# A change to a kernel

A Trainium2 kernel in Tile. Each change is traced through the code before it is run; then its result is given, and at the end why.

## The inputs

From the reference program:

~~~python
D_MODEL = 1024
BATCH = 1
SEQ = 1024
DEPTH = 1
GRID_W = 64
CTX_LEN = 256
MLSTM_HEADS = 4
MLSTM_DH = 128
MLSTM_W = MLSTM_HEADS * MLSTM_DH
MLSTM_CHUNK = 64
QK_CONV = 3
N_GATES = 4 * MLSTM_HEADS
ATTN_HEADS = 8
KV_HEADS = 2
ATTN_DH = 64
ATTN_W = ATTN_HEADS * ATTN_DH
KV_W = KV_HEADS * ATTN_DH
GQA_GROUP = ATTN_HEADS // KV_HEADS
WINDOW = 128
ATTN_BLOCK = 128
ROPE_BASE = 10000.0
ROPE_AXIS_PAIRS = ATTN_DH // 4
MIX_W = MLSTM_W + ATTN_W
IN_SPLITS = (2 * MLSTM_W, 3 * MLSTM_W, 4 * MLSTM_W, 4 * MLSTM_W + N_GATES,
             4 * MLSTM_W + N_GATES + ATTN_W, 4 * MLSTM_W + N_GATES + ATTN_W + KV_W)
IN_COLS = 4 * MLSTM_W + N_GATES + ATTN_W + 2 * KV_W
D_FF = 2816
FFN_CONV = 3
EPS = 1e-6
kernel_name = 'hymba_mlstm_swa_convglu_dit'
_drawn_inputs = setup_inputs
def setup_inputs(seed: int = 0) -> dict:
    key = jax.random.key(seed)
    ks = jax.random.split(key, 20)
    nrm = lambda k, shape, s: jax.random.normal(k, shape, jnp.float32) * s
    f_bias = jnp.linspace(3.0, 6.0, MLSTM_HEADS, dtype=jnp.float32)
    zero_h = jnp.zeros((MLSTM_HEADS,), jnp.float32)
    gate_base = jnp.stack([zero_h, f_bias, zero_h, f_bias]).reshape(-1)
    return {
        'x': nrm(ks[0], (BATCH, SEQ, D_MODEL), 1.0),
        'c': nrm(ks[1], (BATCH, D_MODEL), 1.0),
        'ctx': nrm(ks[2], (BATCH, CTX_LEN, D_MODEL), 1.0),
        'c_ctx': nrm(ks[3], (D_MODEL,), 1.0),
        'w_ada': nrm(ks[4], (DEPTH, D_MODEL, 6 * D_MODEL), 0.5 * D_MODEL ** -0.5),
        'b_ada': nrm(ks[5], (DEPTH, 6 * D_MODEL), 0.02),
        'norm_mix': 1.0 + nrm(ks[6], (DEPTH, D_MODEL), 0.02),
        'norm_ffn': 1.0 + nrm(ks[7], (DEPTH, D_MODEL), 0.02),
        'w_in': nrm(ks[8], (DEPTH, D_MODEL, IN_COLS), D_MODEL ** -0.5),
        'gate_b': gate_base[None, :] + nrm(ks[9], (DEPTH, N_GATES), 0.1),
        'qk_conv_w': nrm(ks[10], (DEPTH, QK_CONV, 2 * MLSTM_W), QK_CONV ** -0.5),
        'qk_conv_b': nrm(ks[11], (DEPTH, 2 * MLSTM_W), 0.02),
        'mlstm_norm': 1.0 + nrm(ks[12], (DEPTH, MLSTM_W), 0.02),
        'attn_sink': nrm(ks[13], (DEPTH, ATTN_HEADS), 0.5),
        'w_out': nrm(ks[14], (DEPTH, MIX_W, D_MODEL), MIX_W ** -0.5),
        'w_up': nrm(ks[15], (DEPTH, D_MODEL, 2 * D_FF), D_MODEL ** -0.5),
        'ffn_conv_w': nrm(ks[16], (DEPTH, FFN_CONV, D_FF), FFN_CONV ** -0.5),
        'ffn_conv_b': nrm(ks[17], (DEPTH, D_FF), 0.02),
        'w_down': nrm(ks[18], (DEPTH, D_FF, D_MODEL), D_FF ** -0.5),
        'final_norm': 1.0 + nrm(ks[19], (D_MODEL,), 0.02),
    }
def setup_inputs(seed=0):
    import zlib
    import numpy as np
    out = dict(_drawn_inputs(seed))
    spreads = {}
    factors = {'ctx': 3.172,
     'norm_mix': 8.0,
     'norm_ffn': 8.0,
     'qk_conv_b': 173.944,
     'mlstm_norm': 32.398,
     'attn_sink': 8.0,
     'ffn_conv_b': 23.414,
     'final_norm': 22.655}
    for name, (base, spread) in spreads.items():
        noise = np.random.default_rng([zlib.crc32(name.encode()), seed]).standard_normal(out[name].shape)
        drawn = base * np.exp(spread * noise) if base else spread * noise
        out[name] = jnp.asarray(drawn.astype(out[name].dtype))
    for name, factor in factors.items():
        out[name] = (out[name] * factor).astype(out[name].dtype)
    return out
~~~

## The kernel

This version passes the check below. Parts that the changes do not touch are left out, as marked.

~~~python
from contextlib import ExitStack
import numpy as np
import concourse.bass as bass
import concourse.tile as tile
from concourse import mybir
F32 = mybir.dt.float32
F32R = mybir.dt.float32r
BF16 = mybir.dt.bfloat16
AF = mybir.ActivationFunctionType
ALU = mybir.AluOpType
AX = mybir.AxisListType
PSUM = bass.MemoryType.PSUM
DRAM = bass.MemoryType.DRAM
P = 128
D = 1024
KT = D // P
# ... lines 17 to 19 left out
NC = CTX // P
# ... lines 21 to 31 left out
XW = 272
# ... lines 33 to 36 left out
GC = (-1, 1, 3, 5)
NA = 1
LAG = 2
LW3 = 12
FN = 7
TN = 7
SA = 2
LW = 5
WBS = (4, 4, 5, 6)
HB = 5
XB = 6
CUT = 4
MV = ((1, 3), (1, 3), (1, 3))
DB = 2
RB1 = 1
RB = 4
AHEAD = 4
SP = {}
_o = 0
for _n, _w in (("c", 2 * KT), ("bsh_a", KT), ("bsc_a", KT), ("nmix", KT), ("b2", 32), ("nffn", KT),
               ("qkc", 32), ("ffc", 4 * NF)):
    SP[_n] = (_o, _o + _w)
    _o += _w
NSP = _o
RW = {}
_o = 0
for _n, _w in (("gain", 512), ("gate_b", 16), ("sink", 8), ("fnorm", 1024)):
    RW[_n] = (_o, _o + _w)
    _o += _w
NRW = _o
def build(tc, I, out, dbg=None):
    nc = tc.nc
    dbg = dbg or {}
    V, S, G, T = nc.vector, nc.scalar, nc.gpsimd, nc.tensor
    top = ExitStack()
    cp = top.enter_context(tc.tile_pool(name="cp", bufs=1))
    ident = cp.tile([P, P], F32, name="ident")
    identr = cp.tile([P, P], F32R, name="identr")
    identb = cp.tile([P, P], BF16, name="identb")
    ones = cp.tile([P, P], F32, name="ones")
    amask = cp.tile([P, 2, P], BF16, name="amask")
    nsink = cp.tile([P, AH], F32, name="nsink")
    sp = cp.tile([P, NSP], F32, name="sp")
    ada2 = cp.tile([P, 32], F32, name="ada2")
    scc = cp.tile([P, KT], F32, name="scc")
    eps_t = cp.tile([P, 1], F32, name="eps_t")
    cp.tile([P, 24], F32, name="pad")
    def spc(n, i=0, w=1):
        a = SP[n][0] + i
        return sp[:, a:a + w]
    def rwc(n, i=0, w=None):
        a, b = RW[n]
        return rw[:, a + i:(b if w is None else a + i + w)]
    nc.sync.dma_start(sp[:], I["sp"])
    nc.sync.dma_start(ident[:], I["cst"][:, 0])
    def dump(name, ap):
        if name in dbg:
            nc.sync.dma_start(dbg[name], ap)
    kvp = top.enter_context(tc.tile_pool(name="kvp", bufs=1, space=DRAM))
    kv_d = kvp.tile([NCH, P, 2 * P], F32, name="kv_d")
    q_d = kvp.tile([NL, P, AH, P], F32, name="q_d")
    row_d = kvp.tile([32, P], F32, name="row_d")
    m_d = kvp.tile([H * NCH, 2, P], F32, name="m_d")
    x2_d = [kvp.tile([P, D], F32, name=f"x2_d{b}") for b in range(NL)]
    act_d = {(n, j): kvp.tile([P, 512], F32, name=f"act_{n}_{j}") for n in ("a11", "a12", "a22", "s1", "s2", "s3", "s4")
             for j in range(KD)}
    rstk = ExitStack()
    rp = rstk.enter_context(tc.tile_pool(name="rp", bufs=1, side="right"))
    ym = rp.tile([P, NL, 512], F32, name="ym")
    p1 = ExitStack()
    hps = [p1.enter_context(tc.tile_pool(name=f"hp{n}", bufs=1)) for n in range(2)]
    hl_ = lambda n: [hps[n].tile([P, KT, 512], F32R, name=f"hl{n}{i}", tag=f"hl{n}{i}") for i in range(2)]
    hl = [hl_(0)]
    cstk = ExitStack()
    sr = cstk.enter_context(tc.tile_pool(name="sr", bufs=2, side="right"))
    hcp = cstk.enter_context(tc.tile_pool(name="hcp", bufs=1, side="right"))
    hc = [hcp.tile([P, KT, CTX], F32R, name=f"hc{i}") for i in range(2)]
    def hsl(part, kt, c):
        if c < NC:
            return hc[part][:, kt, c * P:(c + 1) * P]
# ... lines 117 to 123 stand in the diff
        raws = {}
        def load(q):
            raws[q] = rawf() if rawf else sr.tile([P, 4, XW], F32, name="wr", tag="wr")
            nc.sync.dma_start(raws[q][:, :, :w], src[:, 4 * q:4 * q + 4, :])
        def cut(q):
            ks, raw = slice(4 * q, 4 * q + 4), raws[q]
            S.copy(hi[:, ks, :w], raw[:, :, :w])
            V.tensor_tensor(out=lo[:, ks, :w], in0=raw[:, :, :w], in1=hi[:, ks, :w].bitcast(F32), op=ALU.subtract)
        if split:
            for q in range(2):
# ... lines 134 to 140 stand in the diff
            if hi is None:
                hi, lo = room()
# ... lines 143 to 148 stand in the diff
    pk = pkk.enter_context(tc.tile_pool(name="pk", bufs=1, space=PSUM))
    pl = plk.enter_context(tc.tile_pool(name="pl", bufs=4, space=PSUM))
    xp = p1.enter_context(tc.tile_pool(name="xp", bufs=2))
    gates = xp.tile([P, NCH, 16], F32, name="gates", bufs=1)
    tri = xp.tile([P, 2, P], F32, name="tri", bufs=1)
    rw = xp.tile([P, 536], F32, name="rw", bufs=1)
    rope = xp.tile([P, 2, NL, ADH], F32, name="rope", bufs=1)
    p0 = ExitStack()
    xt = p0.enter_context(tc.tile_pool(name="xt", bufs=1))
    xin = p0.enter_context(tc.tile_pool(name="xin", bufs=XB))
    xT = xt.tile([P, KT, NCH * P], F32, name="xT")
    ssum = xt.tile([P, NCH], F32, name="ssum")
    rstd = xt.tile([P, NCH], F32, name="rstd")
    sc = xt.tile([P, 2 * KT], F32, name="sc")
    arow = ym[:, 1]
    scp = ym[:, 2, 0:32 * KT].rearrange("p (k j) -> p k j", k=KT)
    sel = xt.tile([P, 2], F32, name="sel")
    modG = xt.tile([P, KT, 2], F32, name="modG")
    modS = xt.tile([P, KT, 2], F32, name="modS")
    V.memset(eps_t[:], EPS)
    V.memset(ones[:], 1.0)
    V.tensor_scalar(out=spc("qkc", 0, 32), in0=spc("qkc", 0, 32), scalar1=0.5, scalar2=None, op0=ALU.mult)
    S.activation(sc[:], spc("c", 0, 2 * KT), AF.Silu)
    V.memset(scp, 0.0)
    V.tensor_copy(scp[:, :, 0:2], sc[:].rearrange("p (k j) -> p k j", j=2))
    V.tensor_reduce(out=sel[:], in_=ident[:].rearrange("p (g v) -> p v g", g=4)[:, 0:2], axis=AX.X, op=ALU.add)
    V.tensor_copy(scc[:], sc[:].rearrange("p (k j) -> p k j", j=2)[:, :, 0])
    xis, pts = {}, {}
    def x_load(c):
        xis[c] = xin.tile([P, D], F32, name="xi", tag="xi")
        src = I["ctx"][c * P:(c + 1) * P, :] if c < NC else I["x"][(c - NC) * P:(c - NC + 1) * P, :]
        nc.sync.dma_start(xis[c][:], src)
    def x_norm(c):
        xi = xis[c]
        S.activation(ym[:, 0].bitcast(BF16), xi[:], AF.Square, accum_out=ssum[:, c:c + 1])
        S.activation(rstd[:, c:c + 1], ssum[:, c:c + 1], AF.Sqrt, bias=eps_t[:], scale=1.0 / D)
        V.reciprocal(rstd[:, c:c + 1], rstd[:, c:c + 1])
        V.tensor_scalar(out=xi[:], in0=xi[:], scalar1=rstd[:, c:c + 1], scalar2=None, op0=ALU.mult)
    def x_trans(c, qs=range(2)):
        xi = xis[c]
        for q in qs:
            pts[c, q] = pl.tile([P, 4, P], F32, name="pt", tag="l")
            for k in range(4):
                kt = 4 * q + k
                T.transpose(pts[c, q][:, k, :], xi[:, kt * P:(kt + 1) * P], ident[:])
    def x_evac(c, qs=range(2)):
        for q in qs:
            e = (S.copy, V.tensor_copy)[q]
            e(xT[:, 4 * q:4 * q + 4, c * P:(c + 1) * P], pts.pop((c, q))[:])
    def bc(ap, n):
        return ap.unsqueeze(2).broadcast_to([ap.shape[0], ap.shape[1], n])
    pas = {}
    def ada_load(n, q, cut=1):
        if n == 3:
            wt = st.tile([P, KT, XW], F32R, name="wt", tag=("wh", "wl")[q])
            wa = wt[:].rearrange("p a b -> p (a b)")[:, 0:2048].bitcast(F32).rearrange("p (k f) -> p k f", k=4)
        else:
            if q == 0:
                was[n] = hps[1].tile([P, KT, 512], F32, name="wa", tag=("hl10", "hl11")[n == 2])
            wa = was[n][:, 4 * q:4 * q + 4]
        w = 4 // cut
        for i in range(cut):
            r0 = 512 * q + P * w * i
            nc.sync.dma_start(
                wa[:, w * i:w * i + w], I["w_ada"][r0:r0 + P * w, 512 * n:512 * n + 512].rearrange("(k p) f -> p k f", p=P))
        wps[n, q] = wa
    def ada_mm(n, q):
        if q == 0:
            if n in (0, 1):
                pas[-1] = pk.tile([P, SEQ], F32, name="pa", tag="pp")
            pas[n] = pas[-1][:, 512 * (n // 2):512 * (n // 2) + 512]
        pa, wa = pas[n], wps.pop((n, q))
        for k in range(4):
            T.matmul(pa[32 * k:32 * k + 32], scp[:, 4 * q + k], wa[:, k, :], start=q == 0, stop=q == 1)
        if q == 1:
            S.copy(arow, pa)
    was, wps = {}, {}
    def ada_vec(n):
        pm = pas[n][:, 0:8]
        for j in range(4):
            T.matmul(pm[:, 2 * j:2 * j + 2], arow[:, j * P:(j + 1) * P], sel[:], start=True, stop=True)
        half, dst = n % 2, (modS, modG)[n // 2]
        k4 = slice(4 * half, 4 * half + 4)
        V.tensor_tensor(out=dst[:, k4], in0=pm[:, 0:8].rearrange("p (j c) -> p j c", j=4),
                        in1=bc(spc(("bsh_a", "bsc_a")[n // 2], 4 * half, 4), 2), op=ALU.add)
        if n >= 2:
            V.scalar_tensor_tensor(out=dst[:, k4], in0=dst[:, k4], scalar=1.0, in1=bc(spc("nmix", 4 * half, 4), 2),
                                   op0=ALU.add, op1=ALU.mult)
    hn = [0]
    def modulate(half, grp, ks=range(4)):
        t0, w, j, dst = ((0, 256, 1, hc), (256, 512, 0, hl[0]), (768, 512, 0, hl[-1]))[grp]
        hhs = {}
        kts = [4 * half + k for k in ks]
        kts.sort(key=lambda kt: kt % 4 not in MV[grp])
        for kt in kts:
            hhs[kt] = ym[:, 3 + hn[0] % HB, :w]
            hn[0] += 1
            eng = V if kt % 4 in MV[grp] else G
            eng.tensor_scalar(out=hhs[kt], in0=xT[:, kt, t0:t0 + w], scalar1=modG[:, kt, j:j + 1],
                              scalar2=modS[:, kt, j:j + 1], op0=ALU.mult, op1=ALU.add)
        for kt in kts:
            S.activation(dst[0][:, kt, 0:w], xT[:, kt, t0:t0 + w], AF.Identity, bias=modS[:, kt, j:j + 1],
                         scale=modG[:, kt, j:j + 1])
            V.tensor_tensor(out=dst[1][:, kt, 0:w], in0=hhs[kt],
                            in1=dst[0][:, kt, 0:w].bitcast(F32), op=ALU.subtract)
    def mm3(ps, st_hi, st_lo, mv_hi, mv_lo, first, last):
        T.matmul(ps, st_hi, mv_hi, start=first, stop=False)
        T.matmul(ps, st_hi, mv_lo, start=False, stop=False)
# ... lines 257 to 263 stand in the diff
            else:
                pool, tag = (pl, "l") if 2 <= c < 6 else (pd, "d")
# ... lines 266 to 272 stand in the diff
        kv = xp.tile([P, 2 * P], F32, name="kv", tag="kv", bufs=3)
        if c < NC:
            S.copy(kv[:], px[:, 16:XW])
        else:
            S.copy(kv[:, P:], px[:, 16 + P:XW])
            kr = xp.tile([P, P], F32, name="kr", tag="kr")
            S.copy(kr[:], px[:, 16:16 + P])
            ta = xp.tile([P, 2, P], F32, name="ta", tag="ta", bufs=1)
            for i in range(2):
                G.tensor_tensor(out=ta[:, i].rearrange("p (h e) -> p h e", h=KVH),
                                in0=kr[:].rearrange("p (h e) -> p h e", h=KVH),
                                in1=rope[:, i, c - NC].unsqueeze(1).broadcast_to([P, KVH, ADH]), op=ALU.mult)
            tv = ta[:].rearrange("p i (a s j) -> p i a s j", s=2, j=16)
            kvv = kv[:, :P].rearrange("p (a s j) -> p a s j", s=2, j=16)
# ... lines 287 to 300 stand in the diff
            x_norm(2); x_trans(1); x_evac(1)
            x_load(7)
            x_norm(3); x_trans(2); x_evac(2)
            x_load(8)
# ... lines 305 to 328 stand in the diff
            x_evac(6)
            x_norm(8)
            ada_mm(1, 0)
            x_trans(7); x_evac(7)
            x_norm(9)
            ada_mm(1, 1)
            x_trans(8); x_evac(8)
            wXf((1,))
            wkq = load_split(I["w_h"][0, 0], 256, split=False)
            nc.sync.dma_start(tri[:], I["cst"][:, 1:3])
            px_mm(4, K0)
            ada_vec(1)
            hl.append(hl_(1))
            x_trans(9, (0,)); x_evac(9, (0,))
            ada_mm(3, 0)
            x_trans(9, (1,)); x_evac(9, (1,))
            px_mm(5, K0)
            modulate(0, 2)
            ada_mm(3, 1)
            ada_vec(3)
            px_mm(6, K0)
            modulate(1, 0)
            px_mm(7, K0)
            px_mm(0, K1)
            px_mm(1, K1)
            modulate(1, 1)
            px_out(0)
            px_mm(2, K1)
            px_out(1)
            px_mm(3, K1)
            modulate(1, 2, (0, 1))
            px_out(2)
            px_mm(4, K1)
            modulate(1, 2, (2, 3))
            px_out(3)
            px_mm(5, K1)
            wkq = wkq()
            px_out(4)
            px_mm(6, K1)
            px_out(5)
            px_mm(7, K1)
# ... lines 370 to 380 stand in the diff
        V.tensor_scalar(out=nsink[:], in0=rwc("sink"), scalar1=-1.0, scalar2=None, op0=ALU.mult)
        px_out(9)
    p0.close()
    mstk = ExitStack()
    gp = mstk.enter_context(tc.tile_pool(name="gp", bufs=1))
    qk = mstk.enter_context(tc.tile_pool(name="qk", bufs=2))
    tp = mstk.enter_context(tc.tile_pool(name="tp", bufs=2))
    astk = ExitStack()
    ap2 = astk.enter_context(tc.tile_pool(name="ap2", bufs=2))
    def g80(name, dt=F32):
        return gp.tile([P, 2, NCH, H], dt, name=name)
    fl = lambda t: t[:].rearrange("p d c h -> p (d c h)")
    gv = gates[:].rearrange("p c (d k h) -> p d k c h", d=2, k=2)
    lf, li, a_, cum, tot = g80("lf"), g80("li"), g80("a_"), g80("cum"), g80("tot")
    z, e_, u_, pz = g80("z"), g80("e_"), g80("u_"), g80("pz")
    rr = gp.tile([40, 2, P], F32, name="rr")
    cm = gp.tile([40, 2, P], F32, name="cm")
    dg = gp.tile([40, 2, 40], F32, name="dg")
    am, cmx = u_, pz
    m0, me = z, e_
    order = (list(range(NCH)), [1, 0] + list(range(NCH - 1, NC - 1, -1)))
    M_ = lf
    gi, gfl, gw, gd = g80("gi"), g80("gfl"), g80("gw"), g80("gd")
    def gate_chain():
        for d in range(2):
            V.tensor_copy(li[:, d], gv[:, d, 0])
            V.tensor_copy(z[:, d], gv[:, d, 1])
        V.scalar_tensor_tensor(out=fl(e_), in0=fl(z), scalar=-1.0, in1=fl(z), op0=ALU.mult, op1=ALU.min)
        S.activation(fl(e_), fl(e_), AF.Exp)
        V.tensor_scalar(out=fl(u_), in0=fl(e_), scalar1=2.0, scalar2=None, op0=ALU.add)
        V.reciprocal(fl(u_), fl(u_))
        V.tensor_tensor(out=fl(e_), in0=fl(e_), in1=fl(u_), op=ALU.mult)
        V.tensor_tensor(out=fl(u_), in0=fl(e_), in1=fl(e_), op=ALU.mult)
        V.tensor_scalar(out=fl(pz), in0=fl(u_), scalar1=1.0 / 15, scalar2=None, op0=ALU.mult)
        for k in (13, 11, 9, 7, 5, 3):
            V.scalar_tensor_tensor(out=fl(pz), in0=fl(pz), scalar=1.0 / k, in1=fl(u_), op0=ALU.add, op1=ALU.mult)
        V.scalar_tensor_tensor(out=fl(pz), in0=fl(pz), scalar=1.0, in1=fl(e_), op0=ALU.add, op1=ALU.mult)
        V.tensor_scalar(out=fl(z), in0=fl(z), scalar1=0.0, scalar2=None, op0=ALU.min)
        V.scalar_tensor_tensor(out=fl(lf), in0=fl(pz), scalar=-2.0, in1=fl(z), op0=ALU.mult, op1=ALU.add)
        yield
        pg = pl.tile([P, 512], F32, name="pg", tag="l")
        for d in range(2):
            T.matmul(pg[:, 40 * d:40 * d + 40], tri[:, d], lf[:, d].rearrange("p c h -> p (c h)"), start=True, stop=True)
        T.matmul(pg[:, 80:160], ones[:], fl(lf), start=True, stop=True)
        V.tensor_copy(fl(cum), pg[:, 0:80])
        V.tensor_copy(fl(tot), pg[:, 80:160])
        V.tensor_tensor(out=fl(a_), in0=fl(li), in1=fl(cum), op=ALU.subtract)
        yield
        pr = pl.tile([P, 512], F32, name="pr", tag="l")
        for d in range(2):
            T.transpose(pr[:40, d * P:d * P + P], a_[:, d].rearrange("p c h -> p (c h)"), ident[:])
        V.tensor_copy(rr[:], pr[:40, 0:2 * P].rearrange("p (d t) -> p d t", d=2))
        V.tensor_tensor_scan(cm[:, 0], rr[:, 0], rr[:, 0], initial=-3e38, op0=ALU.max, op1=ALU.max)
        V.tensor_tensor_scan(cm[:, 1, ::-1], rr[:, 1, ::-1], rr[:, 1, ::-1], initial=-3e38, op0=ALU.max, op1=ALU.max)
        V.tensor_scalar(out=dg[:, 0], in0=ident[:40, :40], scalar1=cm[:, 0, P - 1:P], scalar2=None, op0=ALU.mult)
        V.tensor_scalar(out=dg[:, 1], in0=ident[:40, :40], scalar1=cm[:, 1, 0:1], scalar2=None, op0=ALU.mult)
        yield
        pc = pl.tile([P, 512], F32, name="pc", tag="l")
        T.matmul(pc[:, 0:80], ones[:40, :], dg[:].rearrange("p d x -> p (d x)"), start=True, stop=True)
        for d in range(2):
            T.transpose(pc[:, 80 + 40 * d:120 + 40 * d], cm[:, d], ident[:40, :40])
        V.tensor_copy(fl(am), pc[:, 0:80])
        V.tensor_copy(fl(cmx), pc[:, 80:160])
        for d in range(2):
            V.memset(m0[:, d, order[d][0]], 0.0)
            for i, c in enumerate(order[d]):
                V.tensor_tensor(out=me[:, d, c], in0=m0[:, d, c], in1=am[:, d, c], op=ALU.max)
                if i + 1 < NCH:
                    V.tensor_tensor(out=m0[:, d, order[d][i + 1]], in0=me[:, d, c], in1=tot[:, d, c], op=ALU.add)
        V.tensor_tensor(out=fl(M_), in0=fl(m0), in1=fl(cmx), op=ALU.max)
        V.tensor_tensor(out=fl(gi), in0=fl(m0), in1=fl(M_), op=ALU.subtract)
        S.activation(fl(gi), fl(gi), AF.Exp)
        V.scalar_tensor_tensor(out=fl(gfl), in0=fl(cum), scalar=-1.0, in1=fl(M_), op0=ALU.mult, op1=ALU.subtract)
        V.tensor_scalar(out=fl(gfl), in0=fl(gfl), scalar1=88.0, scalar2=None, op0=ALU.min)
        S.activation(fl(gfl), fl(gfl), AF.Exp)
        V.tensor_tensor(out=fl(gw), in0=fl(a_), in1=fl(me), op=ALU.subtract)
        S.activation(fl(gw), fl(gw), AF.Exp)
        V.tensor_scalar(out=fl(gw), in0=fl(gw), scalar1=float(DH) ** -0.5, scalar2=None, op0=ALU.mult)
        V.tensor_tensor(out=fl(gd), in0=fl(m0), in1=fl(me), op=ALU.subtract)
        S.activation(fl(gd), fl(gd), AF.Exp)
        yield
        pr = pl.tile([P, 512], F32, name="pr", tag="l")
        for d in range(2):
            T.transpose(pr[:40, d * P:d * P + P], M_[:, d].rearrange("p c h -> p (c h)"), ident[:])
        V.tensor_copy(rr[:], pr[:40, 0:2 * P].rearrange("p (d t) -> p d t", d=2))
        nc.sync.dma_start(m_d[:], rr[:])
        nc.sync.dma_start(tri[:], I["cst"][:, 3:5])
# ... lines 468 to 482 left out
    def dense(h, wkq, wvo, kT, qT, va):
# ... lines 484 to 489 left out
        def kq(which):
# ... lines 491 to 495 left out
            if which == 0:
                for kt in range(KT):
                    for (sw, part) in parts:
                        T.matmul(pc_[:, :CTX], wkq[sw][:, kt, cs], hc[part][:, kt, :], start=kt == 0 and sw + part == 0,
                                 stop=kt == KT - 1 and part == 1)
# ... lines 501 to 503 left out
            for kt in range(KT):
                for (sw, part) in parts:
                    for n in range(2):
                        T.matmul(pp[:, 512 * n:512 * n + 512], wkq[sw][:, kt, cs],
                                 hl[n][part][:, kt, :], start=kt == 0 and sw + part == 0, stop=kt == KT - 1 and part == 1)
                yield work(1.28)
            todo.extend(conv_silu(kT[:, CTX:] if which == 0 else qT[:], pp, SEQ, cb))
        def vo(b):
            pv = pd.tile([P, 512], F32, name="pv", tag="d")
            for kt in range(KT):
                mm3(pv[:, :256], hsl(0, kt, NC + b), hsl(1, kt, NC + b), wvo[0][0][:, kt, :256], wvo[0][1][:, kt, :256],
                    kt == 0, kt == KT - 1)
# ... lines 516 to 523 left out
        for kt in range(KT):
            mm3(pc_[:, :CTX], wvo[0][0][:, kt, 0:P], wvo[0][1][:, kt, 0:P], hc[0][:, kt, :], hc[1][:, kt, :],
                kt == 0, kt == KT - 1)
# ... lines 527 to 533 left out
        for c in range(NC):
            T.transpose(pt[:, c * P:(c + 1) * P], vct[:, c * P:(c + 1) * P], ident[:])
# ... lines 536 to 549 left out
    def mlstm(h, kT, qT, va):
# ... lines 551 to 559 left out
        def tr(c):
            pn = pl.tile([P, 512], F32, name="pn", tag="l")
            T.transpose(pn[:, 0:P], kT[:, c * P:(c + 1) * P], ident[:])
# ... lines 563 to 579 left out
        for i, c in enumerate(order[1][:-1]):
# ... lines 581 to 585 left out
            T.matmul(pn[:, P:P + E1], kwb[:], va[:, c], start=True, stop=True)
# ... lines 587 to 610 left out
        def step(c, ps):
            T.matmul(ps, kwf[:, c], va[:, c], start=True, stop=True)
# ... lines 613 to 619 left out
        def first(c):
            b = c - NC
            pe = pl.tile([P, 512], F32, name="pe", tag="l")
            T.matmul(pe[:, 0:P], kT[:, c * P:(c + 1) * P], qT[:, b * P:(b + 1) * P], start=True, stop=True)
# ... lines 624 to 627 left out
        def second(c):
# ... lines 629 to 632 left out
            T.matmul(pj[:, 0:E1], qs, cfs.pop(0), start=True, stop=True)
            T.matmul(pj[:, E1:2 * E1], qs, cbk[:, b], start=True, stop=True)
            for d in range(2):
                T.matmul(pi[:, d * E1:(d + 1) * E1], ee[:, b, d], va[:, c], start=True, stop=True)
# ... lines 637 to 644 left out
            def rest():
# ... lines 646 to 651 left out
            return rest()
# ... lines 653 to 674 left out
        for _ in tail:
# ... lines 676 to 689 left out
        else:
            for _ in finish():
                pass
    def ada_second():
        pieces = [(n, kt) for n in range(8) for kt in range(KT)]
        tiles = {}
        def load(i):
            if i < len(pieces):
                n, kt = pieces[i]
                tiles[i] = ap2.tile([P, 512], F32, name="w2", tag="w2")
                nc.sync.dma_start(tiles[i][:], I["w_ada"][kt * P:(kt + 1) * P, 2048 + n * 512:2048 + (n + 1) * 512])
        def total(n, acc):
            pq = pl.tile([P, 512], F32, name="pq", tag="l")
            for j in range(4):
                T.matmul(pq[:, j:j + 1], acc[:, j * P:(j + 1) * P], ones[:, 0:1], start=True, stop=True)
            V.tensor_tensor(out=ada2[:, 4 * n:4 * n + 4], in0=pq[:, 0:4], in1=spc("b2", 4 * n, 4), op=ALU.add)
        load(0)
        load(1)
        yield
        prev = None
        for i, (n, kt) in enumerate(pieces):
# ... lines 711 to 717 left out
            load(i + 2)
            if kt == 3 and n:
                total(n - 1, prev)
            prev = acc if kt == KT - 1 else prev
# ... lines 722 to 727 left out
    def kprep(c):
# ... lines 729 to 733 left out
        for g in range(KVH):
            T.transpose(pt[:, g * P:(g + 1) * P], kb[:, g].rearrange("p a e -> p (a e)"), ident[:])
# ... lines 736 to 739 left out
    def qproj(i, b):
        px = pd.tile([P, 512], F32, name="px", tag="d")
        for kt in range(KT):
            mm3(px[:, :256], hsl(0, kt, NC + b), hsl(1, kt, NC + b), wq[i][0][:, kt, :256], wq[i][1][:, kt, :256],
                kt == 0, kt == KT - 1)
# ... lines 745 to 749 left out
        S.activation(qt, px[:, :256], AF.Copy, scale=float(ADH) ** -0.5)
# ... lines 751 to 759 left out
    def qtrans(i, b):
# ... lines 761 to 766 left out
        for j in range(4):
            T.transpose(pt[:, j * P:(j + 1) * P].bitcast(F32R), qs[:, j].rearrange("p a e -> p (a e)"), identr[:])
# ... lines 769 to 771 left out
    def load_wo(kt, eng, pool, tag=None):
        raw = wm.tile([P, D], F32, name="wor", tag="wor", bufs=2)
        nc.sync.dma_start(raw[:], I["w_out"][kt * P:(kt + 1) * P, :])
# ... lines 775 to 799 left out
    def qgen():
        for t, (i, b) in enumerate(qseq):
# ... lines 802 to 804 left out
            for _ in range(-(-len(kgens) // max(2 * NL - 1 - t, 1))):
# ... lines 806 to 811 left out
    ahead_load = lambda h, i: load_split(I["w_h"][h, i] if h < H else I["w_q"][i], 256, split=False, alloc=False)
    wvo = load_split(I["w_h"][0, 1], 256)
# ... lines 814 to 828 left out
    for _ in chain:
        pass
    dump("lf", fl(lf)); dump("cum", fl(cum)); dump("M", fl(M_)); dump("m0", fl(m0))
    for h in range(H):
# ... lines 833 to 835 left out
        else:
            wq = [wkq]
            late = lambda: wq.append(load_split(I["w_q"][1], 256, lambda: pq.tile([P, 4, 256], F32, name="wr", tag="rga")))
            for _ in ada:
                pass
            V.scalar_tensor_tensor(out=ada2[:, 16:24], in0=ada2[:, 16:24], scalar=1.0, in1=spc("nffn", 0, KT), op0=ALU.add, op1=ALU.mult)
            prw = pl.tile([P, 512], F32, name="prw", tag="l")
            T.transpose(prw[:32, 0:P], ada2[:], ident[:])
# ... lines 844 to 852 left out
        with tc.manual_schedule(engines=order_):
            dn = dense(h + 1, wkq, wvo, *nh) if nh else qgen()
            rate = RATE if nh else RATE3
            for n, _ in enumerate(mlstm(h, *cur)):
# ... lines 857 to 889 left out
            for _ in dn:
# ... lines 891 to 908 left out
    def wout_m(b):
        pt = pT.tile([P, 512], F32, name="pt", tag="l")
        for j in range(4):
            T.transpose(pt[:, j * P:(j + 1) * P], ym[:, b, j * P:(j + 1) * P], ident[:])
# ... lines 913 to 919 left out
        nc.sync.dma_start(xb[:], I["x"][b * P:(b + 1) * P, :])
        yield
        for n in range(2):
            ns = slice(512 * n, 512 * n + 512)
            po = pO.tile([P, 512], F32, name="po", tag="o")
            for kt in range(4):
                js = slice(kt * P, (kt + 1) * P)
                mm3(po[:], ph[:, js], pl_[:, js], wos[kt][0][:, ns], wos[kt][1][:, ns], kt == 0, kt == 3)
# ... lines 928 to 932 left out
    def wout_f(b):
# ... lines 934 to 943 left out
        for n in range(2):
            ns = slice(512 * n, 512 * n + 512)
            po = pO.tile([P, 512], F32, name="po", tag="o")
            for kt in range(4):
                mm3(po[:], yh[:, kt], yl[:, kt], wos[4 + kt][0][:, ns], wos[4 + kt][1][:, ns], kt == 0, kt == 3)
# ... lines 949 to 953 left out
    class Pair:
# ... lines 955 to 963 left out
        def S(self, j):
# ... lines 965 to 970 left out
            T.matmul(sps[:, 256:512], QT[:, h], kT2[0][:, g, 0:CTX], start=True, stop=False)
            T.matmul(sps[:, 256:512], QT[:, h], kT2[1][:, g, 0:CTX], start=False, stop=True)
            T.matmul(band, QT[:, h], kT2[0][:, g, bs], start=True, stop=False)
            T.matmul(band, QT[:, h], kT2[1][:, g, bs], start=False, stop=False)
            if b > 0:
                T.matmul(band[:, 0:P], identb[:], amask[:, 0], start=False, stop=b == NL - 1)
            if b < NL - 1:
                T.matmul(band[:, (nb - 1) * P:nb * P], identb[:], amask[:, 1], start=False, stop=True)
# ... lines 979 to 999 left out
        def tr(self, i):
# ... lines 1001 to 1003 left out
            for kk, kb in enumerate(self.kr(i)):
                for j in range(2):
                    T.transpose(self.pt[i][:, (2 * kk + j) * P:(2 * kk + j + 1) * P], self.p[j][:, kb * P:(kb + 1) * P],
                                ident[:])
# ... lines 1008 to 1018 left out
        def pv(self, i):
# ... lines 1020 to 1022 left out
            for m, part in enumerate((self.ph, self.pl)):
                for kk, kb in enumerate(self.kr(i)):
                    c = kb if kb < NC else self.lb + kb
                    T.matmul(self.u[:], vv[:, c, self.g], part[i][:, kk * 2 * P:(kk + 1) * 2 * P],
# ... lines 1027 to 1041 left out
    for _ in w0:
# ... lines 1043 to 1104 left out
    for f_ in fill:
        for _ in f_:
# ... lines 1107 to 1118 left out
    def split2(hi, lo, src):
        S.copy(hi, src)
        V.tensor_tensor(out=lo, in0=src, in1=hi.bitcast(F32), op=ALU.subtract)
    er = eW.tile([P, 2, 512], F32, name="er")
    e0 = [eW.tile([P, 2, 512], F32R, name=f"e0{n}") for n in "hl"]
    nc.sync.dma_start(er[:], I["w_up"][0, :, 0:2].rearrange("p q k f -> p q (k f)"))
# ... lines 1125 to 1132 left out
    ys, hns, rs, pts, raws, tbs = ({} for _ in range(6))
    sub = lambda e, o, x, y: e.tensor_tensor(out=o, in0=x, in1=y, op=ALU.subtract)
# ... lines 1135 to 1143 left out
    def wout_n(b, n):
# ... lines 1145 to 1147 left out
        for kt in range(4):
            mm3(po[:], yh[:, kt], yl[:, kt], wos[4 + kt][0][:, ns], wos[4 + kt][1][:, ns], kt == 0, kt == 3)
# ... lines 1150 to 1166 left out
    def trans(b, kts=None):
        w = 2 if b == 4 else 4
        if not kts:
            pts[b] = [pT.tile([P, 4, P], F32, name="pt", tag="t") for _ in range(KT // w)]
        else:
            pts.setdefault(b, [None] * 4)
            for i in sorted({kt // 2 for kt in kts}):
                pts[b][i] = pT.tile([P, 4, P], F32, name="pt", tag="t")
        for kt in kts or range(KT):
            T.transpose(pts[b][kt // w][:, kt % w], hns[b][:, kt * P:(kt + 1) * P], ident[:])
    def evac(b, kts=None):
        w = KT // len(pts[b])
# ... lines 1179 to 1182 left out
        for kt in kts or range(KT):
# ... lines 1184 to 1189 left out
    def split(eng, b, blk, w, src, defer=False):
        ts = slice(b % 4 * P, b % 4 * P + P)
        hi, lo = (hB[i][:, blk:blk + w, :, ts] for i in range(2))
        (V.tensor_copy if defer else S.copy)(hi, src)
        rest = lambda: sub(eng, lo, src, hi.bitcast(F32))
        return rest if defer else rest()
# ... lines 1196 to 1207 left out
    split_t1 = lambda b: split(V, b, T1, 1, raws[b - 4][:, 0:1])
    split_t2 = lambda b: split(V, b, T2, 1, tbs[b][:])
    def split34(b):
        parts = [(raws[b][:, 0:1], T3), (raws[b - 4][:, 1:2], T4)]
        ts = slice(b % 4 * P, b % 4 * P + P)
        for src, blk in parts:
            S.copy(hB[0][:, blk:blk + 1, :, ts], src)
        def lo():
            for src, blk in parts:
                sub(V, hB[1][:, blk:blk + 1, :, ts], src, hB[0][:, blk:blk + 1, :, ts].bitcast(F32))
        return lo
    def prod(ps, wt, j, blk, first, last, kts=range(4)):
        for kt in kts:
            ks = slice(kt * P, kt * P + P)
            for (sw, part) in ((0, 0), (0, 1), (1, 0)):
                T.matmul(ps[:], wt[sw][:, j, ks], hB[part][:, blk, kt, :], start=first and kt == 0 and sw + part == 0,
# ... lines 1224 to 1238 left out
    for i, b in enumerate(order):
# ... lines 1240 to 1252 left out
        lo = split(V if b == last else G, pp, B11, 2, raws[pp][:], True) if pp is not None and pp < 4 else None
# ... lines 1254 to 1260 left out
        if pp is not None and pp >= 4:
# ... lines 1262 to 1264 left out
            split(V, pp, B22, 1, raws[pp][:, 1:2])
# ... lines 1266 to 1299 left out
    def load_R(m, ts=(0, 1), R=None):
        R = R or [fr.tile([P, 2 + 3 * t, 512], F32, name=f"R{'ab'[t]}", tag=f"R{t}") if t in ts else None for t in range(2)]
        for t in ts:
            R[t] = R[t] or fr.tile([P, 2 + 3 * t, 512], F32, name=f"R{'ab'[t]}", tag=f"R{t}")
            nc.sync.dma_start(R[t][:, 0:2], I["w_up"][m, :, 2 * t:2 * t + 2].rearrange("p q k f -> p q (k f)"))
# ... lines 1305 to 1311 left out
    def wsplit(R, n, eng=V):
        src = (R[0][:], R[1][:, 2:4], R[1][:, 0:2], R[1][:, 4:5])[n]
        w = src.shape[1]
        wt = [fw.tile([P, w, 512], F32R, name=f"w{n}{w}", tag=f"w{n}{w}", bufs=5 if w == 2 else 2) for n in "hl"]
        S.copy(wt[0][:], src)
        sub(eng, wt[1][:], src, wt[0][:].bitcast(F32))
        return wt
    R = load_R(0)
# ... lines 1320 to 1323 left out
    split(V, 7, B22, 1, raws[7][:, 1:2])
    split(V, 4, B22, 1, raws[4][:, 1:2])
# ... lines 1326 to 1347 left out
    split(V, 7, T3, 1, raws[7][:, 0:1])
    split(V, 4, T3, 1, raws[4][:, 0:1])
    sum4(7)
    sum4(4)
    split(V, 7, T4, 1, raws[3][:, 1:2])
    split(V, 4, T4, 1, raws[0][:, 1:2])
# ... lines 1354 to 1358 left out
    R = load_R(blocks[1])
# ... lines 1360 to 1363 left out
    class Block:
# ... lines 1365 to 1408 left out
        def combine(self):
            tt, put = self.tt, lambda n, src: nc.sync.dma_start(act_d[n, self.m % KD][:], src)
# ... lines 1411 to 1424 left out
    def wblock(k, d, kt):
        return I["w_down"][(KD * k + kt) * P:(KD * k + kt + 1) * P, 512 * d:512 * d + 512]
# ... lines 1427 to 1445 left out
    R = load_R(blocks[2])
    for i in range(1, NF):
# ... lines 1448 to 1457 left out
        if i == 1:
# ... lines 1459 to 1477 left out
            R = load_R(blocks[3], (1,), Rn)
# ... lines 1479 to 1493 left out
        if i == NF - 2:
            nc.sync.dma_start(er[:], I["w_down"][0:2 * P, 0:512].rearrange("(k p) f -> p k f", p=P))
# ... lines 1496 to 1513 left out
        R = Rn and load_R(blocks[i + 2], (1,), Rn)
# ... lines 1515 to 1531 left out
    def wpair(dst, k, d, j):
        n = len(PAIRS[j])
        r0 = (KD * k + PAIRS[j][0]) * P
        nc.sync.dma_start(dst[:, 0:n], I["w_down"][r0:r0 + n * P, 512 * d:512 * d + 512].rearrange("(k p) f -> p k f", p=P))
    def apair(dst, n, kts):
        for x, kt in enumerate(kts):
            nc.sync.dma_start(dst[:, x], act_d[n, kt][:])
    def halves2(srcs, n, tag, g):
# ... lines 1540 to 1542 left out
        for src in srcs:
            w = src.shape[1]
            split2(t[0][:, x:x + w], t[1][:, x:x + w], src)
# ... lines 1546 to 1552 left out
    for a, kt in ((a6, 6), (a7, 7)):
# ... lines 1554 to 1601 left out
    def load(n):
        if n >= len(steps):
            return
        p, j = steps[n]
        W_ = {"m1": b11, "m6": b11, "m7": b22, "m4": b11}[p][j] if p in ("m1", "m6", "m7", "m4") else raw()
        blk = {"m1": (0, 0), "m2": (1, 0), "m3": (1, 1), "m5": (0, 1)}.get(p)
        if blk:
            wpair(W_, *blk, j)
        if p == "m5":
            more[n] = raw()
            wpair(more[n], 0, 0, j)
        A_ = pair(gt, "ar", tag="ar", bufs=3)
        apair(A_, left[p], PAIRS[j])
        raws[n] = W_, A_
    def scaled(e, dst, src, b, d):
        e.tensor_tensor(out=dst, in0=src, in1=gfr[:, halves[d]], op=ALU.mult)
# ... lines 1618 to 1661 left out
    after = {"m1": lambda i: S.copy(us[i][:], X[i][:]), "m6": lambda i: add(V, us[i][:], Y[i][:], us[i][:]),
             "m2": after_m2, "m7": after_m7, "m5": after_m5, "m4": after_m4}
    products = [("m1", X, True), ("m6", Y, True), ("m2", X, False), ("m7", Y, True), ("m5", X, True), ("m4", Y, True),
                ("m3", X, False)]
    def dprod(ps, w, ac, i, first, last, fresh):
        js = slice(i * P, i * P + P)
        for n, (sa, sw) in enumerate(((0, 0), (0, 1), (1, 0))):
            T.matmul(ps[:], ac[sa][:, js], w[sw], start=first and n == 0, stop=last and n == 2,
# ... lines 1670 to 1673 left out
    for t, (p, ps, fresh) in enumerate(products):
        for j in range(NP):
            n = NP * t + j
            load(n + AHEAD)
# ... lines 1678 to 1707 left out
            if n == NP + 2:
                nc.sync.dma_start(gfr[:], row(3))
                nc.sync.dma_start(fnr[:], I["rw"][0:1, 536:NRW].broadcast_to([P, D]))
# ... lines 1711 to 1739 left out
def host_pack(inp):
    f = lambda n: np.asarray(inp[n])
    cols = lambda a: np.ascontiguousarray(a.reshape(-1, P).T)
# ... lines 1743 to 1747 left out
    kp = lambda a: a.reshape(KT, P, -1).transpose(1, 0, 2)
    r["w_x"] = np.ascontiguousarray(kp(np.concatenate([w_in[:, 2048:2064], w_in[:, 2576:2832]], 1)))
    wh = np.empty((H, 2, P, KT, 256), np.float32)
# ... lines 1751 to 1814 left out
~~~

## The check

Each version is built for the chip and then run in the instruction-level simulator with its race detector on. The run must end, and the outputs must be finite and agree with the reference within bounds. A version can fail by a data race, a semaphore race, a deadlock, NaN or inf, wrong values, a read of memory that it has not written, or a refusal by the build. The simulator fills memory that was never written with NaN and refuses most reads of bytes that still belong to an earlier tile. Tile gives a tile its slot at its first write; tiles of one tag take their slots in the order in which the code first writes them, while other ready work may be reordered; a deadlock over slots is found when the kernel is built. The race detector takes semaphore waits and drains, with what follows from them, as order. Queue order serves between TensorE's matmuls and transposes, except in the row-tile case below; on another engine it does not order a compute instruction's write after an earlier compute instruction's read, whatever the distance. It also counts as data races, when nothing orders them, two engines on one PSUM bank and 32-partition quadrant, reads included; two matmuls from different row tiles of one tiling mode into one bank and quadrant; and two Pool instructions in which different Q7 cores both read or both write the same 16 partitions, the cores being counted from each operand's start partition. A wait on an engine's compute instruction covers its earlier compute instructions. Most reads of SBUF or PSUM bytes last written under another tensor's name are refused, padding included.

## Change 1, to the kernel above

~~~diff
--- before.py
+++ after.py
@@ -117,7 +117,7 @@
         c -= NC
         return hl[c // 4][part][:, kt, c % 4 * P:(c % 4 + 1) * P]
     st = p1.enter_context(tc.tile_pool(name="st", bufs=2))
-    def load_split(src, w, rawf=None, split=True, alloc=True):
+    def load_split(src, w, rawf=None, split=True, alloc=True, now=range(2)):
         room = lambda: [st.tile([P, KT, XW], F32R, name=n, tag=n)[:].rearrange("p a b -> p (a b)")[:, :KT * w]
                         .rearrange("p (k f) -> p k f", k=KT) for n in ("wh", "wl")]
         hi, lo = room() if alloc else (None, None)
@@ -134,7 +134,7 @@
                 load(q)
                 cut(q)
             return hi, lo
-        for q in range(2):
+        for q in now:
             load(q)
         def rest(qs=range(2)):
             nonlocal hi, lo
@@ -143,6 +143,7 @@
             for q in qs:
                 cut(q)
             return hi, lo
+        rest.load = load
         return rest
     pdk, pkk, plk, pa_ = (ExitStack() for _ in range(4))
     pd = pdk.enter_context(tc.tile_pool(name="pd", bufs=2, space=PSUM, side="right"))
@@ -257,7 +258,7 @@
         T.matmul(ps, st_lo, mv_hi, start=False, stop=last)
     pxs = {}
     def px_mm(c, kts):
-        if kts[0] == 0:
+        if c not in pxs:
             if c in (6, 7):
                 pas[c] = pk.tile([P, SEQ], F32, name="pa", tag="pp") if c == 6 else pas[6]
                 pxs[c] = pas[c][:, 512 * (c - 6):512 * (c - 6) + 512]
@@ -266,7 +267,7 @@
                 pxs[c] = pool.tile([P, 512], F32, name="px", tag=tag)
         px = pxs[c]
         for kt in kts:
-            mm3(px[:, :XW], hsl(0, kt, c), hsl(1, kt, c), wX[0][:, kt, :], wX[1][:, kt, :], kt == 0, kt == KT - 1)
+            mm3(px[:, :XW], hsl(0, kt, c), hsl(1, kt, c), wX[0][:, kt, :], wX[1][:, kt, :], kt == K0[0], kt == K1[-1])
     def px_out(c):
         px = pxs.pop(c)
         V.tensor_tensor(out=gates[:, c, :], in0=px[:, 0:16], in1=rwc("gate_b"), op=ALU.add)
@@ -287,14 +288,20 @@
             G.tensor_tensor(out=kvv[:, :, 0], in0=tv[:, 0, :, 0], in1=tv[:, 1, :, 1], op=ALU.subtract)
             G.tensor_tensor(out=kvv[:, :, 1], in0=tv[:, 1, :, 0], in1=tv[:, 0, :, 1], op=ALU.add)
         nc.sync.dma_start(kv_d[c], kv[:])
-    K0, K1 = range(4), range(4, 8)
+    K0, K1 = (1, 3, 0, 2), (5, 7, 4, 6)
+    def warm(n):
+        for _ in range(n):
+            T.transpose(wps_[:, 0:P], ident[:], ident[:])
     with tc.manual_schedule(engines={mybir.EngineType.PE, mybir.EngineType.DVE, mybir.EngineType.Activation,
                                      mybir.EngineType.Pool}):
         with tc.manual_schedule(engines={mybir.EngineType.SP}):
-            for c in range(6):
+            for c in range(5):
                 x_load(c)
-            ada_load(0, 0); ada_load(0, 1); ada_load(2, 0); ada_load(2, 1)
-            wX = load_split(I["w_x"], XW, split=False, alloc=False)
+            ada_load(0, 0); ada_load(0, 1)
+            wX = load_split(I["w_x"], XW, split=False, alloc=False, now=(0,))
+            ada_load(2, 0); ada_load(2, 1)
+            x_load(5)
+            wX.load(1)
             x_norm(0)
             x_norm(1); x_trans(0); x_evac(0)
             x_load(6)
@@ -305,24 +312,26 @@
             x_norm(4); x_trans(3); x_evac(3)
             x_load(9)
             ada_mm(0, 0)
-            x_norm(5); x_trans(4); x_evac(4)
+            x_trans(4); x_evac(4)
             ada_mm(0, 1)
             ada_load(1, 0); ada_load(1, 1)
-            x_trans(5); x_evac(5)
+            wXf, wX = wX, wX((0,))
             ada_vec(0)
             ada_mm(2, 0)
             ada_mm(2, 1)
             ada_load(3, 0); ada_load(3, 1)
             nc.sync.dma_start(rw[:], I["rw"][0:1, 0:536].broadcast_to([P, 536]))
             nc.sync.dma_start(rope[:], I["rope"])
-            wXf, wX = wX, wX((0,))
             ada_vec(2)
             modulate(0, 0)
             px_mm(0, K0)
+            x_norm(5)
             px_mm(1, K0)
             modulate(0, 1)
+            x_trans(5)
+            px_mm(2, K0)
+            x_evac(5)
             x_norm(6)
-            px_mm(2, K0)
             x_norm(7)
             x_trans(6)
             px_mm(3, K0)
@@ -370,11 +379,11 @@
             amf = xin.tile([P, D], F32, name="amf", tag="xi")[:, :2 * P].rearrange("p (a b) -> p a b", a=2)
             nc.sync.dma_start(amf, I["cst"][:, 5:7])
         px_out(6)
-        px_mm(8, range(8))
+        px_mm(8, K0 + K1)
         px_out(7)
         V.tensor_scalar(out=rwc("gain"), in0=rwc("gain"), scalar1=0.5, scalar2=None, op0=ALU.mult)
         V.tensor_copy(identr[:], ident[:])
-        px_mm(9, range(8))
+        px_mm(9, K0 + K1)
         px_out(8)
         V.tensor_copy(identb[:], ident[:])
         V.tensor_copy(amask[:], amf)
~~~

### Trace

1. The hunks in order.
- `load_split` gains `now=range(2)`; the non-split path loads only `for q in now`; `rest.load = load` exposes the loader. Touches `raws`, tag "wr" of pool `sr` (bufs=2).
- `px_mm` allocates on `c not in pxs`; start is `kt == K0[0]`, stop is `kt == K1[-1]`. Touches PSUM tags "d", "l", "pp".
- `K0, K1 = (1, 3, 0, 2), (5, 7, 4, 6)`; `warm` is defined.
- `x_load(5)` and the q=1 load of `w_x` move after `ada_load(2, 1)`; the q=0 load moves before `ada_load(2, 0)`. Tag "xi" (XB=6), tag "wr".
- `wX((0,))` moves up to before `ada_vec(0)` and before `ada_load(3, ·)`. Tags "wh", "wl" of `st` (bufs=2).
- `x_norm(5)`, `x_trans(5)`, `x_evac(5)` move down past `modulate(0, 1)`; `px_mm(2, K0)` sits between the last two. Touches `xis[5]`, `xT`, tag "l" (bufs=4).
- `px_mm(8)` and `px_mm(9)` run over `K0 + K1`.

2. `warm` names `wps_`, which the printed lines do not define. No printed line calls `warm`, so the name is never evaluated.

3. `load_split`. Callers without `now` get `range(2)` as before. For `w_x`: `load(0)` runs inside the call, `wX.load(1)` runs while `wX` is still `rest`, and both fill the same `raws`. `cut(0)` reads `raws[0]` at `wX((0,))`; `cut(1)` reads `raws[1]` at `wXf((1,))`. Two "wr" tiles take two slots, each written by DMA before its cut.

4. PSUM flags. `K0[0]` is 1 and `K1[-1]` is 6. A chunk runs kt 1, 3, 0, 2, then 5, 7, 4, 6: start falls on the first matmul, stop on the last, also for `K0 + K1`. `pxs[c]` is created on the K0 call and popped only in `px_out`, after K1, so the K1 call reuses it. For c=6, 7 the halves of a [P, 1024] fp32 tile are 2048 bytes each, separate banks. The order of summation alone changes.

5. Tags "wh"/"wl". New order of first writes on "wh": `hi` of `wX` (cut 0), then `wt` of `ada_load(3, 0)`, then `hi` of `wkq`. Two slots hold the first two; `wkq` is created after `ada_load(3)`'s readers `ada_mm(3, ·)` are traced or, at `load_split(I["w_h"][0, 0], ...)`, allocated with its first write at `wkq()`, after `ada_mm(3, 1)`. The same holds for "wl". No cycle arises here.

6. Tag "xi", six slots. Writes in order: 0–4, 5, then `x_load(6)` after `x_trans(0)`, 7 after `x_trans(1)`, 8 after `x_trans(2)`, 9 after `x_trans(3)`. Tile 9 takes the slot of tile 3, so none of these waits on tile 5. `amf` comes later and finds slots 4 or 5 released. The late `x_trans(5)` does not block the SP queue.

7. Tag "l", four slots. In the new order: `x_trans(5)` takes two `pt` tiles, `px_mm(2, K0)` takes a third, `x_evac(5)` frees two. `x_trans(6)` takes two (three live with px2), `px_mm(3, K0)` takes the fourth, `x_evac(6)` frees two. `x_trans(7)` and `x_trans(8)` use the two free slots in turn. Peak is four, and each evacuation depends on transposes ahead of it on TensorE. No slot deadlock.

8. Who writes `xT` for chunk 5? Only `x_evac(5)`: `e(xT[:, 4 * q:4 * q + 4, c * P:(c + 1) * P], ...)`, columns 640 to 768 for c=5, kt 0–3 by `S.copy` (q=0) and kt 4–7 by `V.tensor_copy` (q=1).

9. Who reads those columns? `modulate(half, grp)` with grp=1 has `t0, w = 256, 512`, so it reads `xT[:, kt, 256:768]`: chunks 2, 3, 4 and 5. `modulate(0, 1)` covers kts 0–3, sorted by `MV[1] = (1, 3)` into 1, 3, 0, 2. Its first instruction is `V.tensor_scalar(out=hhs[1], in0=xT[:, 1, 256:768], ...)`, followed by kt 3 on V, kt 0 and 2 on G, then four `S.activation` reads of the same ranges.

10. Order in the new code: `px_mm(0, K0)`, `x_norm(5)`, `px_mm(1, K0)`, `modulate(0, 1)`, `x_trans(5)`, `px_mm(2, K0)`, `x_evac(5)`. The diff removes `x_trans(5); x_evac(5)` from their place before `ada_vec(0)`. So `modulate(0, 1)` now comes before the only write of `xT[:, 0:4, 640:768]`. Is there an earlier writer? Printed evacuations before that point are chunks 0 to 4, columns 0 to 640. `xT` is a fresh tile of pool `xt`, opened in `p0` at the start, and no printed line memsets it.

11. Can the scheduler put the evacuation first? Dependencies come from the traced order, so the reads in `modulate(0, 1)` precede the write, and the `S.copy` of `x_evac(5)` for q=0 is a write after those reads. On ScalarE it also stands behind the four activations in the code's order. The read of columns 640–768 therefore meets bytes of `xT` that nothing has written, on every schedule. The tile holds its slot from `x_evac(0)`, so the build has a written tile; the fault is in one column range.

12. What follows if the read went through: `hl[0][0]` and `hl[0][1]` columns 384–512, kt 0–3, would carry NaN. `hsl` maps c=5 to `hl[0][part][:, kt, 384:512]`, which `px_mm(5, K0)` uses as the stationary operand, so gates and `kv_d[5]` would be NaN. `px_mm(2, K0)` reads columns 0–128 only and would be unaffected. `modulate(1, 1)` comes after `x_evac(5)` and reads written kt 4–7.

13. Remaining neighbours. `x_norm(5)` writes `ym[:, 0]`, while `hhs` uses `ym[:, 3..7]` and `arow` is `ym[:, 1]`: disjoint. It needs `xis[5]`, loaded earlier in the trace. The moved `cut(0)` reads `raws[0]` and writes `hi[:, 0:4]`, `lo[:, 0:4]`, the range K0 reads; `px_mm(0, K1)` follows `wXf((1,))`. These close.

14. Weighing. Slots, PSUM flags and the split load close in steps 3–7. The certain fault is step 11: `modulate(0, 1)` reads `xT[:, 0:4, 640:768]` before `x_evac(5)` writes it. The unwritten read is met first; NaN in `hl[0]` and the outputs would be its consequence. The forecast is a failure by a read of never-written memory.

Verdict before the run: it reads memory that it has not written, or goes out of bounds (chance of passing: 3 in 100).

### Result

The version read memory that it had not written, or went out of bounds.

~~~text
RuntimeError: Attempt to read data for sbuf tensor xT_207 (id: 25) accessed memory that's partially uninitialized
~~~

## Trying a fix

Step 11 found this fault: the message's `xT_207` is `xT`, and its partially uninitialized part is columns 640 to 768, kt 0–3. The repair must put `x_evac(5)` ahead of `modulate(0, 1)`, which itself must stay ahead of `px_mm(2, K0)`, the first reader of its `hl[0]` output.

~~~diff
--- before.py
+++ after.py
@@ -328,8 +328,8 @@
             x_norm(5)
             px_mm(1, K0)
+            x_trans(5)
+            x_evac(5)
             modulate(0, 1)
-            x_trans(5)
             px_mm(2, K0)
-            x_evac(5)
             x_norm(6)
             x_norm(7)
~~~

Chunks 2 to 5 of `xT` are now all written before `modulate(0, 1)` reads 256 to 768. The late `x_load(5)` and `x_norm(5)`, the early split and the new K order stay. On tag "l", the two `pt` tiles of chunk 5 are released without waiting for `px_mm(2, K0)`, so the peak remains four. The failing version was built and ran, which speaks against a slot deadlock; a later hidden fault is the remaining risk. Chance of passing: 89 in 100.

The patched version passed the check.

The run confirms the order of write and read; no chip ran the patched version. It cures the fault and keeps the late `x_load(5)`, the early split and the new K order, giving up the placement of `px_mm(2, K0)` between `x_trans(5)` and `x_evac(5)`. "The repair must put" is too strong: splitting the columns of `modulate(0, 1)` would also serve.

## Why change 1 failed

The rule comes from the code: a traced read such as the `tensor_scalar` and `activation` reads in `modulate` has to follow the write of every byte that it takes, and `modulate` reads by group what `x_evac` writes by chunk. Before the change, `x_trans(5); x_evac(5)` ahead of `ada_vec(0)` protected the call.

By the code, a chip would be harmed too (not run): stale SBUF bytes would enter `hl[0]` and, through `px_mm(5, K0)`, `gates` and `kv_d[5]`.

The trace in hindsight. Steps 8 to 11 decided it. Step 1 is wrong that `x_norm(5)` moves past `modulate(0, 1)`: it stands before `px_mm(1, K0)` and that call, as step 10 lists it, and only `x_trans(5)` and `x_evac(5)` pass it. Step 1 also has the q=1 load of `w_x` moving after `ada_load(2, 1)`, where it already stood. One clause of step 5 is false: "`wkq` is created after `ada_load(3)`'s readers `ada_mm(3, ·)` are traced". The `load_split(I["w_h"][0, 0], ...)` call precedes `ada_mm(3, 0)`; only the first write, at `wkq()`, follows `ada_mm(3, 1)`, and that carries the step. Step 2 rested on left-out lines; the build completing shows `warm` raised no error. Steps 4 and 12 took the values of `SEQ` and `CTX` from the reference's `SEQ` and `CTX_LEN`; the printed kernel lines do not define them. The failing version was built, which settles the slot questions of steps 5 to 7 for its order; the pass settles them for the patched version. The NaN path of step 12 was not run.

To carry over. When a per-chunk producer such as `x_evac(c)` is moved later in the trace, work out the column range of every grouped reader it now passes (`t0:t0 + w` in `modulate`) and check whether that range includes the moved chunk.
